# A change to a kernel

A Trainium2 kernel in raw Bass. Each change is traced through the code before it is run; then its result is given, and at the end why.

## The inputs

From the reference program:

~~~python
D_MODEL = 2048
BATCH = 1
SEQ = 256
DEPTH = 2
CHUNK = 64
GDN_HEADS = 8
GDN_HEAD_DIM = 128
GDN_WIDTH = GDN_HEADS * GDN_HEAD_DIM
GDN_CONV = 4
CONV_WIDTH = 1024
CONV_KERNEL = 31
ATT_HEADS = 8
ATT_KV_HEADS = 2
ATT_HEAD_DIM = 128
ATT_WIDTH = ATT_HEADS * ATT_HEAD_DIM
ATT_KV_WIDTH = ATT_KV_HEADS * ATT_HEAD_DIM
IDX_HEADS = 8
IDX_HEAD_DIM = 64
TOPK_MAX = 256
QBLOCK = 128
REL_BUCKETS = 32
REL_MAX_DIST = 128
N_BRANCH = 3
EPS = 1e-6
IN_SPLITS = (3 * GDN_WIDTH, GDN_WIDTH, GDN_HEADS, GDN_HEADS, 2 * CONV_WIDTH, CONV_WIDTH,
             ATT_WIDTH, ATT_KV_WIDTH, ATT_KV_WIDTH, ATT_WIDTH, IDX_HEADS * IDX_HEAD_DIM,
             IDX_HEAD_DIM, IDX_HEADS, N_BRANCH * D_MODEL)
N_IN = sum(IN_SPLITS)
kernel_name = 'hybrid_gdn_conformer_dsa_trunk'
_drawn_inputs = setup_inputs
def setup_inputs(seed: int = 0) -> dict:
    key = jax.random.key(seed)
    ks = jax.random.split(key, 24)
    d = D_MODEL
    def nrm(k, shape, scale):
        return jax.random.normal(k, shape, jnp.float32) * scale
    return {
        'x': nrm(ks[0], (BATCH, SEQ, d), 1.0),
        'c': nrm(ks[1], (BATCH, d), 1.0),
        'rel_bias': nrm(ks[2], (REL_BUCKETS, ATT_HEADS), 0.5),
        'w_ada': nrm(ks[3], (DEPTH, d, 3 * d), 0.5 * d ** -0.5),
        'b_ada': nrm(ks[4], (DEPTH, 3 * d), 0.02),
        'norm_g': 1.0 + nrm(ks[5], (DEPTH, d), 0.02),
        'w_in': nrm(ks[6], (DEPTH, d, N_IN), d ** -0.5),
        'b_gate': nrm(ks[7], (DEPTH, N_BRANCH * d), 0.02),
        'conv_a_w': nrm(ks[8], (DEPTH, GDN_CONV, 3 * GDN_WIDTH), GDN_CONV ** -0.5),
        'a_log': jnp.log(jax.random.uniform(ks[9], (DEPTH, GDN_HEADS), jnp.float32, 1.0, 16.0)),
        'dt_bias': -4.0 + nrm(ks[10], (DEPTH, GDN_HEADS), 0.5),
        'gdn_norm_g': 1.0 + nrm(ks[11], (DEPTH, GDN_HEAD_DIM), 0.02),
        'w_proj_a': nrm(ks[12], (DEPTH, GDN_WIDTH, d), GDN_WIDTH ** -0.5),
        'conv_b_w': nrm(ks[13], (DEPTH, CONV_KERNEL, CONV_WIDTH), CONV_KERNEL ** -0.5),
        'conv_b_b': nrm(ks[14], (DEPTH, CONV_WIDTH), 0.02),
        'ln_b_g': 1.0 + nrm(ks[15], (DEPTH, CONV_WIDTH), 0.02),
        'ln_b_b': nrm(ks[16], (DEPTH, CONV_WIDTH), 0.02),
        'w_proj_b': nrm(ks[17], (DEPTH, CONV_WIDTH, d), CONV_WIDTH ** -0.5),
        'q_norm_g': 1.0 + nrm(ks[18], (DEPTH, ATT_HEAD_DIM), 0.02),
        'k_norm_g': 1.0 + nrm(ks[19], (DEPTH, ATT_HEAD_DIM), 0.02),
        'w_proj_c': nrm(ks[20], (DEPTH, ATT_WIDTH, d), ATT_WIDTH ** -0.5),
        'w_out': nrm(ks[21], (DEPTH, d, d), d ** -0.5),
    }
def setup_inputs(seed=0):
    import zlib
    import numpy as np
    out = dict(_drawn_inputs(seed))
    spreads = {}
    factors = {'rel_bias': 4.21,
     'b_ada': 3.475,
     'norm_g': 7.317,
     'b_gate': 8.0,
     'gdn_norm_g': 8.0,
     'conv_b_b': 8.0,
     'ln_b_g': 8.0,
     'ln_b_b': 8.0,
     'q_norm_g': 8.0,
     'k_norm_g': 8.0}
    for name, (base, spread) in spreads.items():
        noise = np.random.default_rng([zlib.crc32(name.encode()), seed]).standard_normal(out[name].shape)
        drawn = base * np.exp(spread * noise) if base else spread * noise
        out[name] = jnp.asarray(drawn.astype(out[name].dtype))
    for name, factor in factors.items():
        out[name] = (out[name] * factor).astype(out[name].dtype)
    return out
~~~

## The kernel

This version passes the check below. Parts that the changes do not touch are left out, as marked.

~~~python
from contextlib import ExitStack
import math
import numpy as np
import concourse.bass as bass
from concourse import mybir
F32 = mybir.dt.float32
F32R = mybir.dt.float32r
ALU = mybir.AluOpType
ACT = mybir.ActivationFunctionType
AX = mybir.AxisListType
P = 128
D = 2048
T = 256
DEPTH = 2
KT = D // P
# ... lines 16 to 51 left out
PIECE = {}
# ... lines 53 to 72 left out
for _n, _s in (("ident", P), ("ones", P), ("tri", P), ("blk", P), ("above", CHUNK), ("below", CHUNK),
# ... lines 74 to 77 left out
def constants():
# ... lines 79 to 82 left out
    def put(name, v, at=0):
        o = CON[name][0] + at
        con[:, o:o + v.shape[1]] = v
    put("ident", np.eye(P, dtype=np.float32))
    put("ones", np.ones((P, P), np.float32))
# ... lines 88 to 116 left out
def trunk(nc, xt, cvec, rel_bias, w_ada, w_first, w_piece, w_misc, b_gate, params, consts, hot, out):
    ctx = ExitStack()
    with ctx:
        base = 16512
        def sb(name, kb, shape, dt=F32, off=0):
            return nc.alloc_sbuf_tensor_at(name, [P] + list(shape), dt, offset=base + int(kb * 1024) + off)
# ... lines 123 to 156 left out
        epsb = tiny("epsb", [3])
# ... lines 158 to 167 left out
        qkv = sb("qkv", 130, [24, T])
        qg, kdec, uu = qkv[:, 0:8, :], qkv[:, 8:16, :], qkv[:, 16:24, :]
# ... lines 170 to 179 left out
        bias = sb("bias", 118, [3 * HEADS * P])
# ... lines 181 to 191 left out
        cacc = sb("cacc", 192, [4, T])
        ctan = sb("ctan", 196, [4, T])
        zs = [sb("zs0", 187, [CT, T]), sb("zs1", 195, [CT, T])]
        zt = sb("zt", 203, [4, T])
# ... lines 196 to 201 stand in the diff
        kbg = sb("kbg", 195, [2, TT, P])
        nn = sb("nn", 197, [4, CHUNK])
        tm = sb("tm", 199, [4, CHUNK])
        um = sb("um", 201, [4, CHUNK])
# ... lines 206 to 220 left out
        adaw = [sb(f"adaw{n}", at, [2, 2, GW]) for n, at in enumerate((154, 162, 187, 195))]
# ... lines 222 to 228 left out
        ps = nc.alloc_psum_tensor("ps", [P, 8, 512], F32)
        pb = [ps[:, 4 + n, :] for n in range(4)]
        rstp = ps[:, 5, T:2 * T]
# ... lines 232 to 234 left out
        def sem(name):
            if name not in sems:
                sems[name] = ctx.enter_context(nc.semaphore(name))
            return sems[name]
        def c_(name, at=0, n=None):
            o, s = CON[name]
            return con[:, o + at:o + at + (n or s)]
        ident, ones = c_("ident"), c_("ones")
        def p_(layer, name, at=0, n=None):
            o, s = PAR[name]
            return par[:, layer, o + at:o + at + (n or s)]
        def spread(ap, at, shape):
            return ap.unsqueeze(at).broadcast_to(shape)
# ... lines 248 to 251 left out
        SHIFT, SCALE, GATING = 0, 1, 2
        def merged_ps(q):
            return ps[:, MERGED_B[q]:MERGED_B[q] + 2, :].rearrange("p b (c t) -> p (b c) t", t=T)
        TURN = G_IN + G_PR
        UNIT_A, UNIT_S = 4, 3
# ... lines 257 to 264 left out
        def turn_units(layer, br, last):
            if br == "b":
                part = (layer, GATING, UNIT_A) if not last else (layer + 1, SHIFT, 0)
            elif br == "a":
                part = (layer + 1, SHIFT, UNIT_A) if not last else (layer + 1, SCALE, 0)
            return part if br != "c" and part[0] < DEPTH else None
# ... lines 271 to 275 left out
        INV_Y = [19, 22]
        HALF = CHUNK // 2
        CHUNKS = (slice(0, CHUNK), slice(CHUNK, 2 * CHUNK))
        def halves(ap, level, upper):
            w = BASE << level
# ... lines 281 to 286 stand in the diff
            sp.dma_start(craw[:], cvec).then_inc(sem("c_landed"), 16)
            sp.dma_start(con[:, 0:2 * P], consts[:, 0:2 * P]).then_inc(sem("con_landed"), 16)
            sp.dma_start(hotsb[0:BUCKETS, :], hot).then_inc(sem("hot_landed"), 16)
            sp.dma_start(rbt[0:BUCKETS, :], rel_bias).then_inc(sem("rb_landed"), 16)
            def masks_load():
# ... lines 292 to 308 left out
            for layer in range(DEPTH):
                h0 = layer * HCL
                def stream(name, g, j, hc, slot):
                    at, n = PIECE[name]
                    if hc >= RING:
                        sp.wait_ge(sem("w_split"), hc - RING + 1)
                    sp.dma_start(raw[:, slot], w_piece[layer, at + g * n + j]).then_inc(raw_landed[slot], 16)
# ... lines 316 to 320 left out
                def mod_load(l, part, kt, u, s):
                    sp.wait_ge(sem("mod_used"), u + 1)
                    sp.dma_start(modw[s][:], w_ada[l, bass.ds(kt * P, P), part * D:(part + 1) * D]
                                 ).then_inc(mod_landed[s], 16)
                hc = h0
                if layer == 0:
# ... lines 327 to 330 left out
                    for n in range(32):
                        ada_load(n)
                        for i, at in ((5, 10), (4, 9), (3, 7), (2, 6), (1, 4), (0, 2)):
                            if n >= at and (n - at) % 8 == 0 and n - at < 24:
                                chunk(6 * ((n - at) // 8) + i)
# ... lines 336 to 351 left out
                for name, n in (("qc", 2), ("kc", 1), ("qi", 1)):
# ... lines 353 to 360 left out
                    if name == "qc":
# ... lines 362 to 365 left out
                        for qb in range(2):
# ... lines 367 to 369 left out
                            dst = bias[:, 0:HEADS * P] if qb == 0 else bias[:, HEADS * P:]
                            sp.dma_start(dst.rearrange("p (h k) -> p h k", h=HEADS), src
                                         ).then_inc(sem("bias_landed"), 16)
                for name, n in (("qkv", 6), ("zc", 2)):
# ... lines 374 to 377 left out
                for br in "cba":
# ... lines 379 to 388 left out
                    def turn(i, last):
                        plan = turn_units(layer, br, last) if br != "c" else None
                        units, units2 = {}, {}
                        if plan:
                            l, part, kt = plan
                            at = passes[(part + 1) % 3] + kt
                            k0 = 0 if last else i * 4
                            def load(n):
                                mod_load(l, part, k0 + (kt + n), k0 + (at + n), n % 2)
# ... lines 398 to 434 left out
        def _(act):
# ... lines 436 to 440 left out
            def rounds(hc, n, s0=0):
                for j in range(n):
                    s = (s0 + j) % RING
                    uses = hc + (j - s)
                    act.wait_ge(raw_landed[s], uses * (16 // RING) + 16)
                    act.wait_ge(sem("w_used"), hc + (j + 1))
                    A.copy(wh[:, s], raw[:, s]).then_inc(sem("w_rounded"), 1)
# ... lines 448 to 460 left out
            for h in range(HEADS):
# ... lines 462 to 464 left out
                A.copy(stage[h // 6][:, h % 6, :], ps[:, h % 4, :]).then_inc(sem("bias_row"), 1)
            act.wait_ge(sem("x_landed"), 16)
            act.wait_ge(sem("eps_ready"), 1)
            for q in range(4):
                A.activation(merged[:, 4 * q:4 * q + 4], xs[:, 4 * q:4 * q + 4], ACT.Square
# ... lines 470 to 472 left out
            for layer in range(DEPTH):
                L1 = layer + 1
                hc = layer * HCL
                def h_high(q):
                    act.wait_ge(sem("gsc_ready"), q + 1)
                    for kt in range(4 * q, 4 * q + 4):
                        last = A.activation(ah[:, kt], merged[:, kt], ACT.Identity, bias=mods[:, kt:kt + 1],
                                            scale=gsc[:, kt:kt + 1])
                        if kt % 2:
                            last.then_inc(sem("hh_ready"), 1)
                def shifted_high(n):
                    act.wait_ge(sem("h_ready"), G_IN * (layer - 1) + n + 1)
                    for kt in range(2 * n, 2 * n + 2):
                        last = A.activation(ah[:, kt], merged[:, kt], ACT.Identity, bias=mods[:, kt:kt + 1])
# ... lines 487 to 523 left out
                for n, dst in enumerate((qk[:, 0:4], qk[:, 4:8], None, qi[:])):
# ... lines 525 to 532 left out
                    if n < 2:
                        A.activation(sqk[:, 4 * n:4 * n + 4], pairv(n), ACT.Square)
                        A.activation(dst, pairv(n), ACT.Copy, scale=p_(layer, "q_g")).then_inc(gemm_free[n], 1)
                    elif n == 2:
                        kpart = ps[:, 0, :].rearrange("p (c t) -> p c t", t=T)
                        A.activation(sqk[:, 8:10], kpart, ACT.Square).then_inc(sem("sqk_ready"), 1)
                        A.copy(qk[:, 8:10], kpart)
                        A.copy(vt[:], ps[:, 1, :].rearrange("p (c t) -> p c t", t=T)).then_inc(gemm_free[0], 1)
# ... lines 541 to 548 left out
                A.activation(sqk[:, 8:10], pb[3].rearrange("p (c t) -> p c t", t=T), ACT.Sqrt,
                             bias=epsb[:, 0:1], scale=1.0 / P)
                A.activation(rq[:], pb[2][:, 0:HEADS * TT], ACT.Sqrt, bias=epsb[:, 2:3]).then_inc(sem("qk_rms"), 1)
# ... lines 552 to 554 left out
                A.activation(gt1[:], gt1[:], ACT.Exp, scale=-1.0)
                A.activation(ea[:], p_(layer, "a_log"), ACT.Exp)
                A.drain()
                A.activation(gt1[:], gt1[:], ACT.Ln, bias=1.0).then_inc(sem("soft_out"), 1)
# ... lines 559 to 566 left out
                def attend_exp(qb, h0=0, h1=HEADS):
                    keys = P * (qb + 1)
                    act.wait_ge(sem("max_ready"), 2 * layer + qb + 1)
                    for h in range(h0, h1):
                        last = A.activation(probs[:, h, 0:keys], probs[:, h, 0:keys], ACT.Exp, bias=mx[:, h:h + 1],
# ... lines 572 to 574 left out
                    if qb == 0:
                        act.wait_ge(sem("gc_ready"), L1)
                        A.activation(beg[:], gc[:, 0], ACT.Exp)
                        A.activation(kde[:], kde[:], ACT.Exp).then_inc(sem("dec_exp"), 1)
                def attend_pt(qb):
                    act.wait_ge(sem("pt_done"), 2 * layer + qb + 1)
                    for kt in range(qb + 1):
                        last = A.copy(pt[:, kt, :, :],
                                      ps[:, 4 + 2 * kt:6 + 2 * kt, :].rearrange("p b (c t) -> p (b c) t", t=P))
                    last.then_inc(sem("pt_ready"), 1)
                def attend_out(qb):
                    act.wait_ge(sem("pv_done"), 2 * layer + qb + 1)
                    A.copy(oc[:, :, qb * P:(qb + 1) * P], ps[:, 4:6, :].rearrange("p b (c t) -> p (b c) t", t=P)
                           ).then_inc(sem("oc_ready"), 1)
                def norm_sq(n):
                    act.wait_ge(sem("silu_done"), L1)
# ... lines 591 to 603 stand in the diff
                    A.copy(yh[:, part], oc[:, part]).then_inc(sem("yc_high"), 1)
                steps = [attend_relu, attend_exp, attend_pt, attend_out]
                for n in range(8):
                    if n < 5:
# ... lines 608 to 617 left out
                        rounds(hc + 5, 3, 1)
                    elif n == 5:
                        rounds(hc, G_IN)
                        act.wait_ge(sem("conv_a"), 6 * layer + n)
# ... lines 622 to 641 stand in the diff
                        tanh_half(ctan[:], cacc[:]).then_inc(sem("conv_a_tanh"), 1)
                    if n >= 6:
                        act.wait_ge(sem("w_used"), hc)
                        act.wait_ge(sem("zt_free"), 6 * layer + n - 5)
                        tanh_half(ztc[:], pairv(n % 2)).then_inc(sem("zt_ready"), 1)
                yc_high(1)
                def gate_tanh(i, n):
                    act.wait_ge(sem("gate_sum"), i + (n + 1))
                    act.wait_ge(sem("gate_free"), i + (n + 1))
                    tanh_half(gate[:], ps[:, 0:2, :]).then_inc(sem("gate_ready"), 1)
                    act.wait_ge(sem("gate_ready"), i + (n + 1))
                    act.sem_inc(gemm_free[0], 1)
                with act.Fori(0, 4) as i:
                    n1 = i + (4 * layer + 1)
                    at = i * TURN + hc
                    rounds(at, 1)
                    act.wait_ge(sem("prep_d"), n1)
                    A.activation(nn[:], nn[:], ACT.Exp, scale=-1.0)
                    A.activation(dec[:], dec[:], ACT.Exp)
                    A.activation(egr[:], pb[0].rearrange("p (c t) -> p c t", t=P), ACT.Exp
                                 ).then_inc(sem("prep_exp"), 1)
                    rounds(at + 1, G_IN, 1)
                    gate_tanh(i, 12 * layer)
                    rounds(at + G_IN + 1, G_PR - 1, 1)
# ... lines 666 to 673 left out
                def scan_out(c):
                    act.wait_ge(sem("scan_o"), 4 * layer + c + 1)
                    r = CHUNKS[1 - c % 2]
                    A.copy(otok[c // 2][r], ps[r, 4:6, :].rearrange("p b (c t) -> p (b c) t", t=P)
# ... lines 678 to 691 left out
                A.activation(lst[:, 1], pb[3][:, T:2 * T], ACT.Sqrt, bias=epsb[:, 0:1], scale=1.0 / CW
# ... lines 693 to 696 left out
                for tt in range(TT):
                    last = A.activation(ps[:, 4 + 2 * tt:6 + 2 * tt, :].rearrange("p b (c t) -> p (b c) t", t=P),
                                        otok[tt][:], ACT.Square)
# ... lines 700 to 705 left out
                A.activation(orms[:], oss[:], ACT.Sqrt, bias=epsb[:, 1:2], scale=4.0 / P).then_inc(sem("o_rms"), 1)
# ... lines 707 to 710 left out
                for u in range(2):
                    last = A.activation(qg.rearrange("p h (c u t) -> p (h c) u t", u=2, t=CHUNK)[:, :, u],
                                        ps[:, 4:8, :].rearrange("p b (m u t) -> p (b m) u t", u=2, t=CHUNK)[:, :, 1 - u],
                                        ACT.Copy, scale=p_(layer, "gdn_g"))
# ... lines 715 to 746 left out
                for j in range(4):
# ... lines 748 to 754 left out
                    if layer < DEPTH - 1 and j > 0:
                        act.wait_ge(sem("x_done"), 4 * layer + j)
                        act.wait_ge(sem("merged_split"), 4 * L1)
                        A.activation(merged[:, 4 * j - 4:4 * j], xs[:, 4 * j - 4:4 * j], ACT.Square
                                     ).then_inc(sem("sq_ready"), 1)
                if layer < DEPTH - 1:
                    rounds(hc, 3)
                    A.activation(craw[:, 0:1], epsb[:, 0:1], ACT.Sqrt)
                    for half in range(2):
                        act.wait_ge(sem("x_half"), half + 1)
                        at = 12 + 2 * half
                        A.activation(merged[:, at:at + 2], xs[:, at:at + 2], ACT.Square
# ... lines 767 to 770 left out
        def _(pe):
            M = nc.tensor
# ... lines 773 to 825 left out
            def sum_squares(layer, q, half=None):
                pe.wait_ge(sem("sq_ready"), 4 * layer + q + 1 + (half or 0))
                for kt in range(4 * q + 2 * (half or 0), 4 * q + (4 if half is None else 2 * half + 2)):
                    mm = M.matmul(pb[1][:, 0:T], ones, merged[:, kt], start=kt == 0, stop=kt == KT - 1)
                if kt == KT - 1:
                    mm.then_inc(sem("ss_ready"), 1)
            def sum_tiles(layer):
                pe.wait_ge(sem("sq_tiles"), layer)
                M.matmul(pb[1][:, 0:T], ones, sqs[:], start=True, stop=False)
            pe.wait_ge(sem("hot_landed"), 16)
            for h in range(HEADS):
# ... lines 837 to 839 left out
                M.matmul(ps[:, h % 4, :], rbb[0:BUCKETS, h % 4], hotsb[0:BUCKETS, :], start=True, stop=True
# ... lines 841 to 843 left out
            def ada_sum(q):
                pe.wait_ge(sem("ada_summed"), q + 1)
                for part in (SHIFT, SCALE):
                    for j in range(4 * q, 4 * q + 4):
                        mm = M.matmul(pb[2][:, part * KT + j:part * KT + j + 1], acc[:, part, j * P:(j + 1) * P],
                                      ones[:, 0:1], start=True, stop=True)
                mm.then_inc(sem("ada_turned"), 1)
            def mod_sum(part, n):
                pe.wait_ge(sem("mod_turned"), n)
                by_quadrant = modr[:].rearrange("p (j q) -> p q j", q=4)
                for q in range(4):
                    mm = M.matmul(pb[0][32 * q:32 * q + 32, part * KT:(part + 1) * KT], c_("lane"), by_quadrant[:, q],
# ... lines 856 to 859 left out
            for layer in range(DEPTH):
# ... lines 861 to 896 left out
                def turn_misc():
                    pe.wait_ge(sem("mrow_ready"), L1)
                    for tt in range(TT):
                        mm = M.transpose(pb[1][:, tt * MISC:(tt + 1) * MISC], mrow[0:MISC, tt * P:(tt + 1) * P],
                                         c_("ident", 0, MISC)[0:MISC, :])
                    mm.then_inc(sem("misc_turned"), 1)
                def qk_sums():
                    pe.wait_ge(sem("ub_ready"), L1)
                    pe.wait_ge(sem("sqk_ready"), L1)
                    for h in range(HEADS):
                        for tt in range(TT):
                            M.matmul(pb[2][:, h * TT + tt:h * TT + tt + 1], sqk[:, h, tt * P:(tt + 1) * P],
                                     ones[:, 0:1], start=True, stop=True)
                    M.matmul(pb[3], ones, sqk[:, 8:10].rearrange("p c t -> p (c t)"), start=True, stop=True
                             ).then_inc(sem("qk_ss"), 1)
                def index_scores(qb):
# ... lines 913 to 918 left out
                    else:
                        pe.wait_ge(sem("oc_ready"), 2 * layer + 1)
                    for h in range(IH):
                        r = slice(64 * (h % 2), 64 * (h % 2) + 64)
                        o = pb[2 * (h % 2) + h // 4][:, (h // 2 % 2) * T:(h // 2 % 2) * T + keys]
                        mm = M.matmul(o, qi[r, h // 2, qb * P:(qb + 1) * P], ki[r, 0:keys], start=True, stop=True)
                    mm.then_inc(sem("idx_done"), 1)
                def logits(qb):
# ... lines 927 to 929 left out
                    if qb == 0:
                        pe.wait_ge(sem("g_ready"), L1)
                        pe.wait_ge(sem("masks_landed"), 16)
                        for n, m in enumerate(("tri", "blk")):
                            M.matmul(pb[0][:, P + n * 16:P + n * 16 + 16], c_(m),
                                     gdec[:].rearrange("p a h -> p (a h)"), start=True, stop=True)
                    for h in range(HEADS):
                        o = pb[h // 2][:, (h % 2) * T:(h % 2) * T + keys]
                        mm = M.matmul(o, qk[:, h, qb * P:(qb + 1) * P], qk[:, 8 + h // 4, 0:keys], start=True,
                                      stop=True)
                    mm.then_inc(sem("logits_done"), 1)
                def turn_probs(qb):
# ... lines 942 to 944 left out
                    for kt in range(qb + 1):
                        for h in range(HEADS):
                            mm = M.transpose(ps[:, 4 + 2 * kt + h // 4, (h % 4) * P:(h % 4 + 1) * P],
                                             probs[:, h, kt * P:(kt + 1) * P], ident)
                    mm.then_inc(sem("pt_done"), 1)
                def values(qb):
                    pe.wait_ge(sem("pt_ready"), 2 * layer + qb + 1)
                    for kv in range(KVH):
                        for kt in range(qb + 1):
                            mm = M.matmul(ps[:, 4 + kv, :], vt[:, kt, kv * P:(kv + 1) * P],
                                          pt[:, kt, 4 * kv:4 * kv + 4, :].rearrange("p h t -> p (h t)"),
                                          start=kt == 0, stop=kt == qb)
# ... lines 957 to 972 stand in the diff
                    group(n % 2, H, before=inside.get(n))
                with pe.Fori(0, 4) as i:
                    n1 = i + (4 * layer + 1)
                    def block4(o, f):
# ... lines 977 to 981 left out
                    def by_chunk(f):
                        for a in range(2):
                            for tt in range(TT):
                                for r in CHUNKS:
                                    mm = f(a, 2 * a + tt, r, slice(tt * P + r.start, tt * P + r.stop))
# ... lines 987 to 995 stand in the diff
                               ).then_inc(sem("prep_kv"), 1)
                        pe.wait_ge(sem("uu_taken"), n1)
                        by_chunk(lambda a, m, r, tr: M.matmul(pb[1][r, m * CHUNK:(m + 1) * CHUNK], kn[:, a, tr],
                                                              kn[:, a, tr], start=True, stop=True)
                                 ).then_inc(sem("prep_gram"), 1)
                    def prep_qk():
                        pe.wait_ge(sem("prep_kvs"), n1)
                        block4(pb[2], lambda o, a, t, m: M.matmul(
                            o, kn[:, a, t], qkv[:, bass.ds(i * 2 + a, 1), t].rearrange("p a t -> p (a t)"),
                            start=True, stop=True)).then_inc(sem("prep_s"), 1)
                    def inv_x(lv):
                        pe.wait_ge(sem("inv_u"), n1 * (LEVELS + 1) + (lv - LEVELS))
                        pe.sem_inc(sem("inv_turns"), 1)
                        for m in range(4):
                            for r in CHUNKS:
                                mm = M.matmul(pb[0][r, m * CHUNK:(m + 1) * CHUNK], nn[r, m], um[r, m], start=True,
                                              stop=True)
                        mm.then_inc(sem("inv_x"), 1)
                    def inv_y(lv):
# ... lines 1015 to 1017 left out
                        for m in range(4):
                            for r in CHUNKS:
                                mm = M.matmul(pb[3][r, m * HALF:(m + 1) * HALF], tm[r, m], halves(xm[r, m], lv, 1),
                                              start=True, stop=True)
                        mm.then_inc(sem("inv_yu"), 1)
                        if lv < LEVELS - 1:
                            for m in range(4):
                                for r in CHUNKS:
                                    mm = M.matmul(pb[1][r, m * HALF:(m + 1) * HALF], xm[r, m],
                                                  halves(tm[r, m], lv, 0), start=True, stop=True)
                            mm.then_inc(sem("inv_yt"), 1)
                    def prep_uw():
                        pe.wait_ge(sem("inv_u"), n1 * (LEVELS + 1))
                        pe.sem_inc(sem("inv_turns"), 1)
                        for m in range(4):
                            for r in CHUNKS:
                                M.matmul(pb[1][r, m * P:(m + 1) * P], um[r, m], vb[r, m // 2, m % 2], start=True,
                                         stop=True)
                        for m in range(4):
                            for c, r in enumerate(CHUNKS):
                                if c == 0 and m % 2 == 0:
                                    continue
                                mm = M.matmul(pb[2 + c][:, m * CHUNK:(m + 1) * CHUNK], kbg[r, m // 2, m % 2], um[r, m],
# ... lines 1041 to 1053 left out
                def ln_sum():
# ... lines 1055 to 1057 left out
                    M.matmul(pb[3][:, 0:T], ones, lss[:, 0], start=True, stop=True).then_inc(sem("ln_sum"), 1)
                def ln_var():
                    pe.wait_ge(sem("ln_sq"), L1)
                    M.matmul(pb[3][:, T:2 * T], ones, lss[:, 1], start=True, stop=True).then_inc(sem("ln_var"), 1)
                def scan_w(c):
                    pe.wait_ge(sem("scan_s"), 3 * layer + c)
                    pe.wait_ge(sem("scan_os"), 4 * layer + c)
                    for h in range(HEADS):
                        mm = M.matmul(ps[:, 4 + h // 4, (h % 4) * P:(h % 4 + 1) * P], wq[:, h, c - 1],
                                      state[:, h], start=h % 4 == 0, stop=False, skip_group_check=True)
                    mm.then_inc(sem("scan_w"), 1)
                def scan_o(c):
# ... lines 1070 to 1074 left out
                    for h in range(HEADS):
                        mm = M.matmul(ps[r, 4 + h // 4, (h % 4) * P:(h % 4 + 1) * P], aT[:, h, tt], vnew[c % 2][:, h],
# ... lines 1077 to 1080 left out
                    if c < NCH - 1:
                        for h in range(HEADS):
                            mm = M.matmul(ps[:, 6 + h // 4, (h % 4) * P:(h % 4 + 1) * P],
                                          kdec[:, h, tt * P:(tt + 1) * P], vnew[c % 2][:, h], start=True, stop=True)
                        mm.then_inc(sem("scan_k"), 1)
                def turn_o():
                    pe.wait_ge(sem("o_scaled"), L1)
                    for h in range(HEADS):
                        for tt in range(TT):
                            at = (h % 2) * T + tt * P
                            mm = M.transpose(ps[:, 4 + h // 2, at:at + P], otok[tt][:, h], ident)
# ... lines 1092 to 1098 left out
                def gate_turns(branch, first, n, before=None, before_proj=None):
                    at = hc + first * TURN
                    with pe.Fori(0, n) as i:
                        gemm(i * TURN + at, i + (gn[0] + first), 0, H, tok=True, before=before)
                        pe.wait_ge(sem("y_split"), 3 * layer + branch)
                        gemm(i * TURN + (at + G_IN), i + (gn[1] + first), 1, Y, G_PR, tok=True, before=before_proj)
# ... lines 1105 to 1108 left out
                def turn_merged(q):
# ... lines 1110 to 1114 left out
                    for ct in range(4):
                        for tt in range(TT):
                            at = (ct % 2) * T + tt * P
                            mm = M.transpose(ps[:, MERGED_B[q] + ct // 2, at:at + P],
# ... lines 1119 to 1139 left out
        @block.vector
        def _(dve):
            V = nc.vector
            def done(s):
# ... lines 1144 to 1149 stand in the diff
            done("eps_ready")
            for n in range(2):
                dve.sem_inc(sem("mod_used"), 1)
            for name in ("glt_free", "gate_free", "zt_free", "gbias_free", "uu_taken"):
# ... lines 1154 to 1165 left out
            def ada_part(q, k0, k1):
                wide, side = ps[:, 6:8, :], acc[:, :, q * GW:(q + 1) * GW]
# ... lines 1168 to 1185 left out
            def mod_unit(kt, u, s, which, last=KT - 1, first=UNIT_A):
# ... lines 1187 to 1189 left out
                wide = ps[:, 4:8, :]
# ... lines 1191 to 1198 left out
                if kt == KT - 1:
                    V.drain()
                    V.transpose(ps[:, 4:8, :].rearrange("p b n -> p (b n)"), acc[:, which])
                    V.drain()
                    V.tensor_reduce(modr[:], ps[:, 4:8, :].rearrange("p b (n j) -> p (b n) j", j=32), AX.X, ALU.add
                                    ).then_inc(sem("mod_turned"), 1)
            def mods_from(layer, part):
                dst = gout[:] if part == GATING else mods[:, part * KT:(part + 1) * KT]
                return V.tensor_tensor(dst, pb[0][:, part * KT:(part + 1) * KT],
                                       p_(layer, "b_ada", part * KT, KT), ALU.add)
# ... lines 1209 to 1218 left out
            def quarter_mods(q):
                part = slice(4 * q, 4 * q + 4)
                dve.wait_ge(sem("ada_turned"), q + 1)
                for n in (SHIFT, SCALE):
                    at = n * KT + 4 * q
                    last = V.tensor_tensor(mods[:, at:at + 4], pb[2][:, at:at + 4], p_(0, "b_ada", at, 4), ALU.add)
# ... lines 1225 to 1227 left out
                V.scalar_tensor_tensor(gsc[:, part], mods[:, KT + 4 * q:KT + 4 * q + 4], 1.0,
                                       p_(0, "norm_g", 4 * q, 4), ALU.add, ALU.mult)
                done("gsc_ready")
            for layer in range(DEPTH):
# ... lines 1232 to 1236 left out
                def h_low(n):
                    pair = slice(2 * n, 2 * n + 2)
                    dve.wait_ge(sem("hh_ready"), n + 1)
                    V.tensor_tensor(al[:, pair], xs[:, pair], ah[:, pair].bitcast(F32), ALU.subtract
                                    ).then_inc(sem("hT_ready"), 1)
                def shifted_low(n):
                    dve.wait_ge(sem("hh_ready"), G_IN * layer + n + 1)
                    for kt in range(2 * n, 2 * n + 2):
                        m = V.scalar_tensor_tensor(al[:, kt], merged[:, kt], mods[:, kt:kt + 1],
                                                   ah[:, kt].bitcast(F32), ALU.add, ALU.subtract)
# ... lines 1247 to 1315 left out
                V.tensor_tensor(ml[:], mraw[:], mh[:].bitcast(F32), ALU.subtract).then_inc(sem("misc_split"), 1)
# ... lines 1317 to 1390 left out
                def cumulated():
                    V.tensor_copy(gc[:], pb[0][:, P:P + 32].rearrange("p (n a h) -> p n a h", n=2, a=TT))
                    V.drain()
                    V.tensor_tensor(kde[:], gc[:, 1], gc[:, 0], ALU.subtract).then_inc(sem("gc_ready"), 1)
                def conv_a(i):
                    dve.wait_ge(sem("w_used"), hc + (i + 1) * G_IN)
                    wide = pairv(i % 2)
                    for back in range(TAPS_A):
                        for ct in range(4):
# ... lines 1400 to 1402 left out
                            else:
                                last = V.scalar_tensor_tensor(cacc[:, ct, back:], wide[:, ct, 0:T - back], w,
# ... lines 1405 to 1438 left out
                def gate_add(i, at, n):
                    dve.wait_ge(sem("gbias_landed"), (i + (n + 1)) * 16)
                    dve.wait_ge(sem("w_used"), i * TURN + (at + G_IN))
                    V.tensor_tensor(ps[:, 0:2, :], ps[:, 0:2, :], spread(gbias[:], 1, [P, TT, GW]), ALU.add
                                    ).then_inc(sem("gate_sum"), 1)
                    done("gbias_free")
                def merge(i, at, n, first):
                    dve.wait_ge(sem("gate_ready"), i + (n + 1))
                    dve.wait_ge(sem("w_used"), i * TURN + (at + TURN))
                    dst = mtok[:, :, bass.ds(i * GW, GW)] if first else mtok[:, :, GW * i:GW * (i + 1)]
                    o = ps[:, 2:4, :]
# ... lines 1450 to 1457 left out
                def prep_inputs(i):
                    V.tensor_copy(gb[:].rearrange("p (a c) t -> p a c t", a=2),
                                  spread(gdec[:, :, bass.ds(i * 2, 2)].rearrange("p c a -> p a c"), 3, [P, 2, TT, P]))
                    V.tensor_copy(kn[:], qkv[:, bass.ds(i * 2 + 8, 2), :])
                    V.tensor_copy(vs[:], qkv[:, bass.ds(i * 2 + 16, 2), :]).then_inc(sem("prep_in"), 1)
                def prep_turn(i):
# ... lines 1464 to 1477 left out
                    for r in CHUNKS:
                        V.tensor_tensor(dd[r].rearrange("p (a c) t -> p a c t", a=2), bank(0)[r, :, :, r],
                                        scal(gc[:, 0], CHUNK, r), ALU.subtract)
# ... lines 1481 to 1506 left out
                    for k in range(BASE - 1, 0, -1):
# ... lines 1508 to 1510 left out
                        V.tensor_tensor(td[:, :, 0:k], td[:, :, 0:k], step[:, :, 0:k], ALU.subtract)
# ... lines 1512 to 1529 left out
                    q = qkv[:, 2 * i:2 * i + 2, :].rearrange("p a (c t) -> p a c t", t=CHUNK)
# ... lines 1531 to 1534 left out
                    for lv in range(LEVELS):
# ... lines 1536 to 1542 left out
                        V.tensor_tensor(u, u, pb[3][:, 0:4 * HALF].rearrange("p (m g s) -> p m g s", m=4, s=BASE << lv),
                                        ALU.subtract).then_inc(sem("inv_u"), 1)
                        if lv < LEVELS - 1:
                            dve.wait_ge(sem("inv_yt"), n1)
                            t = halves(tm[:], lv, 0)
                            V.tensor_tensor(t, t, pb[1][:, 0:4 * HALF].rearrange("p (m g s) -> p m g s", m=4,
                                                                                 s=BASE << lv),
                                            ALU.subtract).then_inc(sem("inv_t"), 1)
# ... lines 1551 to 1556 left out
                def split_yc(half):
                    dve.wait_ge(sem("yc_high"), 2 * layer + half + 1)
                    part = slice(4 * half, 4 * half + 4)
                    s = V.tensor_tensor(yl[:, part], oc[:, part], yh[:, part].bitcast(F32), ALU.subtract)
                    if half:
                        s.then_inc(sem("y_split"), 1)
# ... lines 1563 to 1583 stand in the diff
                hc += 2 * G_IN
                V.scalar_tensor_tensor(oc[:, 4:8], oc[:, 4:8], 0.5, zsc[:, 4:8], ALU.mult, ALU.mult)
                done("yc_ready")
                for i in range(4):
                    prep_turn(i)
                hc += 4 * TURN
                def scan_v(c):
# ... lines 1591 to 1594 left out
                    else:
                        dve.wait_ge(sem("scan_w"), 3 * layer + c)
                        V.tensor_tensor(vnew[c % 2][r], u, ps[r, 4:6, :].rearrange("p b (c t) -> p (b c) t", t=P),
                                        ALU.subtract).then_inc(sem("scan_v"), 1)
                def scan_s(c):
                    dve.wait_ge(sem("scan_k"), 3 * layer + c + 1)
                    for h in range(HEADS):
                        dk = ps[:, 6 + h // 4, (h % 4) * P:(h % 4 + 1) * P]
                        if c == 0:
                            last = V.tensor_copy(state[:, h], dk)
                        else:
                            last = V.scalar_tensor_tensor(state[:, h], state[:, h], elast[:, h, c:c + 1], dk,
# ... lines 1607 to 1616 left out
                V.tensor_tensor(ub[:, 0:4], ub[:, 0:4], spread(lst[:, 0], 1, [P, 4, T]), ALU.subtract)
                scan_s(0)
                V.tensor_tensor(ub[:, 4:8], ub[:, 4:8], spread(lst[:, 0], 1, [P, 4, T]), ALU.subtract)
# ... lines 1620 to 1641 left out
                V.tensor_reduce(oss[:].rearrange("p a h -> p (a h)"),
                                ps[:, 4:8, :].rearrange("p b (c t) -> p (b c) t", t=P), AX.X, ALU.add
# ... lines 1644 to 1651 left out
                for tt in range(TT):
                    last = V.tensor_tensor(otok[tt][:], otok[tt][:], spread(orms[:, tt], 2, [P, HEADS, P]), ALU.mult)
# ... lines 1654 to 1662 left out
                V.tensor_tensor(yl[:], ub[:], yh[:].bitcast(F32), ALU.subtract).then_inc(sem("y_split"), 1)
# ... lines 1664 to 1667 left out
                def turn(i, br, n0, last_a=False):
                    plan = turn_units(layer, br, i == 3)
                    if plan:
                        l, part, kt = plan
                        at = passes[(part + 1) % 3] + kt
                        k0 = 0 if i == 3 else i * 4
                    def units(first, end):
                        for n in range(first, end):
                            if plan:
                                mod_unit(k0 + (kt + n), k0 + (at + n), n % 2, 0 if part == GATING else 1 - part,
                                         first={GATING: 0, SHIFT: UNIT_A, SCALE: UNIT_S}[part])
# ... lines 1679 to 1691 left out
                V.tensor_tensor(yl[:], qg, yh[:].bitcast(F32), ALU.subtract).then_inc(sem("y_split"), 1)
# ... lines 1693 to 1701 left out
                def merged_low(q):
                    dve.wait_ge(sem("mgh_ready"), 4 * layer + q + 1)
                    V.tensor_tensor(al[:, 4 * q:4 * q + 4], merged_ps(q),
                                    ah[:, 4 * q:4 * q + 4].bitcast(F32), ALU.subtract
# ... lines 1706 to 1714 left out
                for j in range(4):
# ... lines 1716 to 1725 left out
                    for ct in range(4):
                        n = 4 * j + ct
                        o = ps[:, 2 * (j % 2) + ct // 2, (ct % 2) * T:(ct % 2 + 1) * T]
                        last = V.scalar_tensor_tensor(xs[:, n], o, gout[:, n:n + 1], xs[:, n], ALU.mult, ALU.add)
# ... lines 1730 to 1787 left out
~~~

## The check

Each version is built for the chip and then run in the instruction-level simulator with its race detector on. The run must end, and the outputs must be finite and agree with the reference within bounds. A version can fail by a data race, a semaphore race, a deadlock, NaN or inf, wrong values, a read of memory that it has not written, or a refusal by the build. The simulator fills memory that was never written with NaN and refuses most reads of bytes that still belong to an earlier tile.

## Change 1, to the kernel above

~~~diff
--- before.py
+++ after.py
@@ -196,6 +196,9 @@
         zsc = sb("zsc", 98, [CT, T])
         ztc = sb("ztc", 118, [4, T])
         nsq = [sb("nsq0", 195, [4, T]), sb("nsq1", 199, [4, T])]
+        nlo = [sb("nlo0", 195, [4, T], F32R), sb("nlo1", 199, [4, T], F32R)]
+        nhi = [sb("nhi0", 154, [4, T], F32R), sb("nhi1", 158, [4, T], F32R)]
+        ones_r = sb("ones_r", 84, [P], F32R)
         kn = sb("kn", 187, [2, T])
         vs = sb("vs", 191, [2, T])
         vb = sb("vb", 193, [2, TT, P])
@@ -281,6 +284,8 @@
             if len(ap.shape) == 2:
                 return ap.rearrange("p (g u s) -> p g u s", u=2, s=w)[:, :, upper, :]
             return ap.rearrange("p m (g u s) -> p m g u s", u=2, s=w)[:, :, :, upper, :]
+        def norm_ps(n):
+            return ps[:, 4:6, :] if n % 2 else ps[:, 6:8, :]
         block = ctx.enter_context(nc.Block())
         @block.sync
         def _(sp):
@@ -591,13 +596,16 @@
                     if n >= 2:
                         act.wait_ge(sem("normed"), 4 * layer + n - 1)
                     at = 4 * NORM[n]
-                    A.activation(nsq[n % 2][:], qkv[:, at:at + 4], ACT.Square).then_inc(sem("nsq_ready"), 1)
-                def norm_rs(n):
-                    act.wait_ge(sem("norm_ss"), 4 * layer + n + 1)
-                    A.activation(nsq[n % 2][:], ps[:, 6:8, :].rearrange("p b (c t) -> p (b c) t", t=T), ACT.Ln,
-                                 bias=epsb[:, 1:2])
+                    A.activation(nsq[n % 2][:], qkv[:, at:at + 4], ACT.Square)
+                    A.activation(nhi[n % 2][:], qkv[:, at:at + 4], ACT.Square).then_inc(sem("nsq_ready"), 1)
+                def norm_rs(*ns):
+                    for n in ns:
+                        act.wait_ge(sem("norm_ss"), 4 * layer + n + 1)
+                        A.activation(nsq[n % 2][:], norm_ps(n).rearrange("p b (c t) -> p (b c) t", t=T), ACT.Ln,
+                                     bias=epsb[:, 1:2])
                     A.drain()
-                    A.activation(nsq[n % 2][:], nsq[n % 2][:], ACT.Exp, scale=-0.5).then_inc(sem("nrs_ready"), 1)
+                    for n in ns:
+                        A.activation(nsq[n % 2][:], nsq[n % 2][:], ACT.Exp, scale=-0.5).then_inc(sem("nrs_ready"), 1)
                 def yc_high(half):
                     act.wait_ge(sem("yc_ready"), 2 * layer + half + 1)
                     part = slice(4 * half, 4 * half + 4)
@@ -622,20 +630,18 @@
                         tanh_half(ctan[:], cacc[:]).then_inc(sem("conv_a_tanh"), 1)
                     else:
                         norm_sq(0)
-                        norm_sq(1)
                         rounds(hc, 1)
                         attend_out(1)
-                        norm_rs(0)
+                        norm_sq(1)
                         rounds(hc + 1, 2, 1)
+                        norm_rs(0, 1)
+                        rounds(hc + 3, 2, 3)
                         norm_sq(2)
-                        norm_rs(1)
-                        rounds(hc + 3, 2, 3)
                         yc_high(0)
                         norm_sq(3)
-                        norm_rs(2)
-                        rounds(hc + 5, 2, 1)
-                        norm_rs(3)
-                        rounds(hc + 7, 1, 3)
+                        rounds(hc + 5, 1, 1)
+                        norm_rs(2, 3)
+                        rounds(hc + 6, 2, 2)
                     hc += 2 * RING
                     if 1 <= n <= 6 and n != 5:
                         act.wait_ge(sem("conv_a"), 6 * layer + n)
@@ -957,16 +963,20 @@
                     mm.then_inc(sem("pv_done"), 1)
                 steps = [index_scores, logits, turn_probs, values]
                 def norm_sums(n):
-                    pe.wait_ge(sem("nsq_ready"), 4 * layer + n + 1)
-                    if n:
-                        pe.wait_ge(sem("nrs_ready"), 4 * layer + n)
+                    pe.wait_ge(sem("nsq_split"), 4 * layer + n + 1)
+                    if n == 1:
+                        pe.wait_ge(sem("oc_ready"), 2 * L1)
+                    if n >= 2:
+                        pe.wait_ge(sem("nrs_ready"), 4 * layer + n - 1)
                     for b in range(2):
-                        mm = M.matmul(pb[2 + b], ones, nsq[n % 2][:, 2 * b:2 * b + 2].rearrange("p c t -> p (c t)"),
-                                      start=True, stop=True)
+                        for part in (nhi, nlo):
+                            mm = M.matmul(norm_ps(n)[:, b], ones_r[:],
+                                          part[n % 2][:, 2 * b:2 * b + 2].rearrange("p c t -> p (c t)"),
+                                          start=part is nhi, stop=part is nlo)
                     mm.then_inc(sem("norm_ss"), 1)
                 inside = {0: {1: [turn_misc, qk_sums], 4: [lambda: index_scores(0)]}, 2: {4: [lambda: turn_probs(0)]},
                           6: {10: [lambda: turn_probs(1)]},
-                          7: {4 * m + 2: [lambda m=m: norm_sums(m)] for m in range(4)}}
+                          7: {at: [lambda m=m: norm_sums(m)] for m, at in enumerate((2, 6, 13, 15))}}
                 for n in range(8):
                     if n not in (0, 2, 6):
                         steps[n % 4](n // 4)
@@ -987,9 +997,9 @@
                         return mm
                     def prep_k():
                         pe.wait_ge(sem("prep_in"), n1)
+                        pe.wait_ge(sem("nrs_ready"), 4 * L1)
                         block4(pb[0], lambda o, a, t, m: M.matmul(o, gb[:, m], c_("tri"), start=True, stop=True)
                                ).then_inc(sem("prep_rows"), 1)
-                        pe.wait_ge(sem("nrs_ready"), 4 * L1)
                         pe.wait_ge(sem("prep_wT"), n1)
                         block4(pb[3], lambda o, a, t, m: M.transpose(o, vs[:, a, t], ident))
                         block4(pb[2], lambda o, a, t, m: M.transpose(o, kn[:, a, t], ident)
@@ -1144,6 +1154,7 @@
                 V.drain().then_inc(sem(s), 1)
             def pairv(pair):
                 return ps[:, 2 * pair:2 * pair + 2, :].rearrange("p b (c t) -> p (b c) t", t=T)
+            V.memset(ones_r[:].bitcast(F32), 1.0)
             V.memset(epsb[:, 0:1], EPS)
             V.memset(epsb[:, 1:2], 4 * EPS)
             V.memset(epsb[:, 2:3], P * EPS)
@@ -1563,21 +1574,30 @@
                 def ln_tiles():
                     V.tensor_reduce(lss[:, 0], ub[:].rearrange("p c t -> p t c"), AX.X, ALU.add
                                     ).then_inc(sem("ln_tiles"), 1)
+                def norm_low(*ms):
+                    for m in ms:
+                        dve.wait_ge(sem("nsq_ready"), 4 * layer + m + 1)
+                        V.tensor_tensor(nlo[m % 2][:], nsq[m % 2][:], nhi[m % 2][:].bitcast(F32), ALU.subtract
+                                        ).then_inc(sem("nsq_split"), 1)
                 def norm_qk(*ms):
                     for m in ms:
                         part = slice(4 * NORM[m], 4 * NORM[m] + 4)
                         dve.wait_ge(sem("nrs_ready"), 4 * layer + m + 1)
                         V.scalar_tensor_tensor(qkv[:, part], qkv[:, part], P ** -0.5 if NORM[m] < 2 else 1.0,
                                                nsq[m % 2][:], ALU.mult, ALU.mult).then_inc(sem("normed"), 1)
+                norm_low(0)
                 z_silu(0, 0, zsc)
                 dve.wait_ge(sem("masks_landed"), 16)
                 dve.wait_ge(sem("oc_ready"), 2 * L1)
                 V.scalar_tensor_tensor(oc[:, 0:4], oc[:, 0:4], 0.5, zsc[:, 0:4], ALU.mult, ALU.mult)
                 done("yc_ready")
+                norm_low(1)
                 norm_qk(0, 1)
                 V.drain()
                 prep_inputs(0)
+                norm_low(2)
                 split_yc(0)
+                norm_low(3)
                 norm_qk(2, 3)
                 V.drain()
                 z_silu(1, 1, zsc)
~~~

### Trace

1. Hunks in order.
- Buffers: `nlo` (F32R) at 195/199 over `nsq`, `nhi` (F32R) at 154/158, `ones_r` (F32R, 512 bytes) at 84.
- `norm_ps(n)`: banks 4-5 for odd n, 6-7 for even n.
- ACT: `norm_sq` makes two Squares; `norm_rs` takes several n, all Ln, drain, all Exp.
- ACT group 7: norm calls and `rounds` reordered.
- PE: `norm_sums` waits on `nsq_split`, `oc_ready` (n == 1) and `nrs_ready` one lower; four F32R matmuls; positions 2, 6, 13, 15.
- PE `prep_k`: the `nrs_ready` wait moves ahead of the bank 4 write.
- DVE: memset of `ones_r`; `norm_low(m)` increments `nsq_split`, called four times.

2. Shapes. `nhi` is [4, 256] fp32, 4096 bytes: 154-158 and 158-162. `qkv` is 24 x 256 x 4 = 24 KiB from 130, so it ends exactly at 154. `adaw0` covers 154-162 but belongs to the opening ada phase. Each matmul takes 2 x 256 = 512 columns, one bank, and `norm_ps(n)[:, b]` is [P, 512]. The stationary `ones_r[:]` is [P, 128]. All match.

3. Rounds in group 7. Pieces are 1 at hc, 2 at hc+1 slot 1, 2 at hc+3 slot 3, 1 at hc+5 slot 1, 2 at hc+6 slot 2: total 8 = `2 * RING` with RING 4. For hc+3 and s0=3: j=0 gives s=3, uses=hc; j=1 gives s=0, uses=hc+4. For hc+5, slot 1: uses=hc+4. For hc+6: slots 2, 3, uses=hc+4. Every `raw_landed` threshold matches its chunk.

4. Can the ring block against the sums? After `hc += 2 * RING`, ACT uses `w_used >= hc` as "group done", so a round at hc+k waits for chunk k and fills the slot for chunk k+4. That reading rests partly on the left-out `group`. With 16 k-tiles and 8 chunks, position p falls in chunk p//2.
- Position 2: PE needs `nsq_split` 4L+1. ACT `norm_sq(0)` comes first and DVE `norm_low(0)` precedes `z_silu(0, 0, zsc)`. Released.
- ACT rounds hc (chunk 0 used), copies `oc`, does `norm_sq(1)`, then rounds hc+1 and hc+2 (chunks 1, 2 used, ahead of position 6).
- Position 6: needs `nsq_split` 4L+2. DVE has passed `z_silu(0)`, the `oc_ready` wait and `norm_low(1)`; `attend_out(1)` needs only `pv_done`, from before group 7.
- ACT `norm_rs(0, 1)` needs both `norm_ss`, available at position 6. Rounds hc+3 and hc+4 need chunks 3 and 4, whose data came from the previous group and from round hc.

5. Second half. `norm_sq(2)` waits for `normed` 4L+1; DVE `norm_qk(0, 1)` runs once `nrs_ready` reaches 4L+2. DVE then does `prep_inputs(0)` and `norm_low(2)`. PE at position 13 needs only chunks up to 6, filled by round hc+2. ACT reaches `yc_high(0)`, whose `yc_ready` was given before `norm_low(1)`, so `split_yc(0)` is released and `norm_low(3)` follows `norm_sq(3)`. Round hc+5 needs chunk 5, tiles 10-11, finished before 13. Position 15 is in chunk 7, filled by round hc+3. `norm_rs(2, 3)` gets both sums before rounds hc+6 and hc+7. No cycle.

6. PSUM. Does sum 1 overwrite banks 4-5 while `attend_out(1)` reads them? `pe.wait_ge(sem("oc_ready"), 2 * L1)` orders it. Sum 0 on banks 6-7 follows `attend_pt(1)` through `pt_ready` in `values(1)`. Sum 2 on 6-7 waits for `nrs_ready` 4L+1; Exp(0) is queued after Ln(0), Ln(1) and the drain, so Ln(0)'s read is finished. Sum 3 on 4-5 waits for 4L+2. Ln(0) reading 6-7 while sum 1 writes 4-5 is in different banks, which the Trainium skill's PSUM page allows.

7. Banks 4-5 afterwards. `prep_k` writes `pb[0]`, bank 4, where sum 3's result is read by Ln(3). The moved wait `nrs_ready >= 4 * L1` now stands before that write; its old place would have been too late. Bank 5 is written after it too. The wait is met independently of `prep_rows`, so moving it adds no cycle.

8. `nsq`/`nlo` share bytes. `norm_low` writes `nsq - nhi` elementwise over its own first input at the same address and step. F32 inputs with two tensors have no two-port mode, so no half-split hazard arises. The first Square has no semaphore, but ACT is a strict FIFO and the second Square, with `nsq_ready`, follows it. PE reads `nlo` after `nsq_split`; Ln overwrites it after `norm_ss`. `norm_sq(2)` overwrites `nsq[0]` after `normed` 4L+1, and `nhi[0]` after ACT's own wait on `norm_ss` of 0, which implies DVE had read it. Parity 1 goes likewise with 4L+2.

9. Accumulation: per bank, `nhi` has start=True, stop=False, then `nlo` start=False, stop=True, with no other start into that bank between them. The first clears the bits over the bank, the second adds. High plus low restores nearly fp32 precision, and 1.0 is exact in any rounding. Values hold.

10. `ones_r`: `V.memset(ones_r[:].bitcast(F32), 1.0)` is the first DVE write; PE's first read follows `nsq_split` from the same in-order DVE. It must survive at 84-84.5 through layer 1. The tenants near 84 are left out, as are those of 154-162 such as `probs`. The printed neighbours `zsc` (98) and `bias` (118-130) stay clear. If `pt` were at 154, `norm_sq(0)` would run ahead of ACT's `pv_done` wait; nothing printed places it there.

11. Is the F32 view a legal producer for an F32R operand? The Trainium skill does not say. The bytes are an exactly representable 1.0; a builder check by producer dtype remains a residual risk.

12. Counters: `nsq_split` has one incrementer, DVE, four per layer; `nrs_ready` stays four per layer from ACT. No rival increments are shown.

13. No printed line yields a fault. The riskiest new access is sum 3 in banks 4-5 against `prep_k`, closed by the moved `nrs_ready` wait; the hidden placements at 84 and 154 are what remain open. The forecast is that the version passes.

Verdict before the run: it passes the check (chance of passing: 73 in 100).

### Result

The version passed the check. It also gave the right result on a Trainium2 chip.

## Why change 1 passed

A near version was refused by the build:

~~~text
AssertionError: memset: ap has dtype dt.float32r, which MEMSET cannot write (the compiler back end fails NEFF generation with NCC_IXCG864, an ISA check); memset a float32 bitcast of the access pattern instead, ap.bitcast(dt.float32), which fills it with the constant's float32 bits (a float32r matmul truncates the low 12 mantissa bits of whatever the tile holds)
  line 1804, in kernel: trunk(nc, **aps)
  line 1150, in trunk: @block.vector
  line 1157, in _: V.memset(ones_r[:], 1.0)
~~~

From that version to this one (the hunks that bear on the fault; 5 others are left out):

~~~diff
--- before.py
+++ after.py
@@ -998,7 +998,7 @@
                     def prep_k():
                         pe.wait_ge(sem("prep_in"), n1)
+                        pe.wait_ge(sem("nrs_ready"), 4 * L1)
                         block4(pb[0], lambda o, a, t, m: M.matmul(o, gb[:, m], c_("tri"), start=True, stop=True)
                                ).then_inc(sem("prep_rows"), 1)
-                        pe.wait_ge(sem("nrs_ready"), 4 * L1)
                         pe.wait_ge(sem("prep_wT"), n1)
                         block4(pb[3], lambda o, a, t, m: M.transpose(o, vs[:, a, t], ident))
@@ -1155,5 +1155,5 @@
             def pairv(pair):
                 return ps[:, 2 * pair:2 * pair + 2, :].rearrange("p b (c t) -> p (b c) t", t=T)
-            V.memset(ones_r[:], 1.0)
+            V.memset(ones_r[:].bitcast(F32), 1.0)
             V.memset(epsb[:, 0:1], EPS)
             V.memset(epsb[:, 1:2], 4 * EPS)
~~~

The place where this most easily breaks is the constant operand. `ones_r` is an F32R tensor, and something must write 1.0 into it before `M.matmul(norm_ps(n)[:, b], ones_r[:],` reads it. The near version wrote `V.memset(ones_r[:], 1.0)`, and the build stopped there: the message says MEMSET cannot write dt.float32r. The deciding rule comes from that message. The passing line is `V.memset(ones_r[:].bitcast(F32), 1.0)`, which stores the float32 bits. The message adds that a float32r matmul truncates the low 12 mantissa bits; those of 1.0 are zero, so the operand stays exact.

Two orderings carry the rest. Sum 1 goes to banks 4-5, which `attend_out(1)` reads, and `pe.wait_ge(sem("oc_ready"), 2 * L1)` holds it. Sum 3 also lands there, and the moved `pe.wait_ge(sem("nrs_ready"), 4 * L1)` now precedes the write of `pb[0]`, which is bank 4. The near version had that wait after the write. Its build stopped earlier, so the consequence was not run; by the code, nothing printed on PE's side orders that write after Ln(3).

The trace in hindsight. The forecast was right. Step 11 met the deciding line but left it as a residual risk; the near version's message and the pass settle it. Steps 6 and 7 correctly close banks 4-5 and 6-7, and the counts in steps 3, 5 and 9 recount the same. Step 4 rested partly on the left-out `group` for its reading of `w_used`, and steps 2 and 10 on unprinted tenants of 154 and 84; the pass settles that none of these broke in the simulator.

To carry over. When a change adds a float32r constant filled by `memset`, check that the instruction's output access pattern is a float32 bitcast and that the value survives truncation of the low 12 mantissa bits. When sums move to other PSUM banks, check that the reader's wait stands before the next write of those banks.
